# A change to a kernel

A Trainium2 kernel in Tile. Each change is traced through the code before it is run; then its result is given, and at the end why.

## The inputs

From the reference program:

~~~python
D_MODEL = 1024
BATCH = 1
SEQ = 1024
DEPTH = 1
D_MIX = D_MODEL
D_SSM = D_MIX // 2
SSM_GROUP = 16
N_SSM_GROUPS = D_SSM // SSM_GROUP
SSM_STATE = 64
N_DIR = 2
D_FOURIER = D_MIX - D_SSM
N_FOURIER_HEADS = 4
FOURIER_HEAD_DIM = D_FOURIER // N_FOURIER_HEADS
D_FF = 2816
CONV_WIDTH = 3
RMS_EPS = 1e-6
DT_MIN = 1e-3
DT_MAX = 1e-1
kernel_name = "hymba_style_s5_fnet_convffn_encoder"
_drawn_inputs = setup_inputs
def setup_inputs(seed: int = 0) -> dict:
    key = jax.random.key(seed)
    ks = jax.random.split(key, 24)
    f32 = jnp.float32
    G, P, H = N_SSM_GROUPS, SSM_STATE, SSM_GROUP
    def nrm(k, shape, scale):
        return jax.random.normal(k, shape, f32) * scale
    x = jax.random.normal(ks[0], (BATCH, SEQ, D_MODEL), f32)
    g_mix = 1.0 + nrm(ks[1], (DEPTH, D_MODEL), 0.02)
    w_in = nrm(ks[2], (DEPTH, D_MODEL, D_MIX), D_MODEL ** -0.5)
    ssm_lam_re = -0.5 * jnp.exp(nrm(ks[3], (DEPTH, N_DIR, G, P), 0.05))
    n_idx = jnp.arange(P, dtype=f32)
    ssm_lam_im = math.pi * n_idx + nrm(ks[4], (DEPTH, N_DIR, G, P), 0.01)
    ssm_log_dt = jax.random.uniform(ks[5], (DEPTH, N_DIR, G), f32,
                                    math.log(DT_MIN), math.log(DT_MAX))
    b_scale = (2.0 * H) ** -0.5
    ssm_b_re = nrm(ks[6], (DEPTH, N_DIR, G, P, H), b_scale)
    ssm_b_im = nrm(ks[7], (DEPTH, N_DIR, G, P, H), b_scale)
    c_scale = P ** -0.5
    ssm_c_re = nrm(ks[8], (DEPTH, N_DIR, G, H, P), c_scale)
    ssm_c_im = nrm(ks[9], (DEPTH, N_DIR, G, H, P), c_scale)
    ssm_d = nrm(ks[10], (DEPTH, D_SSM), 1.0)
    w_glu = nrm(ks[11], (DEPTH, D_SSM, D_SSM), D_SSM ** -0.5)
    b_glu = nrm(ks[12], (DEPTH, D_SSM), 0.02)
    w_fourier = nrm(ks[13], (DEPTH, N_FOURIER_HEADS, FOURIER_HEAD_DIM, FOURIER_HEAD_DIM),
                    FOURIER_HEAD_DIM ** -0.5)
    w_out = nrm(ks[14], (DEPTH, D_MIX, D_MODEL), D_MIX ** -0.5)
    g_ffn = 1.0 + nrm(ks[15], (DEPTH, D_MODEL), 0.02)
    w_up = nrm(ks[16], (DEPTH, D_MODEL, 2 * D_FF), D_MODEL ** -0.5)
    conv_w = nrm(ks[17], (DEPTH, CONV_WIDTH, 2 * D_FF), CONV_WIDTH ** -0.5)
    conv_b = nrm(ks[18], (DEPTH, 2 * D_FF), 0.02)
    w_down = nrm(ks[19], (DEPTH, D_FF, D_MODEL), D_FF ** -0.5)
    g_final = 1.0 + nrm(ks[20], (D_MODEL,), 0.02)
    return {
        "x": x, "g_mix": g_mix, "w_in": w_in,
        "ssm_lam_re": ssm_lam_re, "ssm_lam_im": ssm_lam_im, "ssm_log_dt": ssm_log_dt,
        "ssm_b_re": ssm_b_re, "ssm_b_im": ssm_b_im, "ssm_c_re": ssm_c_re, "ssm_c_im": ssm_c_im,
        "ssm_d": ssm_d, "w_glu": w_glu, "b_glu": b_glu, "w_fourier": w_fourier,
        "w_out": w_out, "g_ffn": g_ffn, "w_up": w_up, "conv_w": conv_w, "conv_b": conv_b,
        "w_down": w_down, "g_final": g_final,
    }
def setup_inputs(seed=0):
    import zlib
    import numpy as np
    out = dict(_drawn_inputs(seed))
    spreads = {}
    factors = {'g_mix': 4.707,
     'ssm_lam_re': 8.0,
     'b_glu': 8.0,
     'g_ffn': 4.033,
     'conv_b': 4.046,
     'g_final': 2.95}
    for name, (base, spread) in spreads.items():
        noise = np.random.default_rng([zlib.crc32(name.encode()), seed]).standard_normal(out[name].shape)
        drawn = base * np.exp(spread * noise) if base else spread * noise
        out[name] = __import__('jax').numpy.asarray(drawn.astype(out[name].dtype))
    for name, factor in factors.items():
        out[name] = (out[name] * factor).astype(out[name].dtype)
    return out
~~~

## The kernel

This version passes the check below. Parts that the changes do not touch are left out, as marked.

~~~python
import math
from contextlib import ExitStack
import numpy as np
import concourse.bass as bass
import concourse.tile as tile
from concourse import mybir
from concourse.masks import make_identity
from concourse._compat import with_exitstack
F32 = mybir.dt.float32
F32R = mybir.dt.float32r
I32 = mybir.dt.int32
AF = mybir.ActivationFunctionType
ALU = mybir.AluOpType
PSUM = bass.MemoryType.PSUM
DRAM = bass.MemoryType.DRAM
P = 128
L = 1024
D = 1024
NS = 8
NCH = 128
D_FF = 2816
NFF = D_FF // P
# ... lines 23 to 31 stand in the diff
    shape[axis] = n
    return ap.broadcast_to(shape)
@with_exitstack
def encoder_block(
    ctx: ExitStack,
    tc: tile.TileContext,
    x, g_mix, w_in, lam_re, lam_im, log_dt, b_re, b_im, c_re, c_im,
    d_skip, w_glu, b_glu, w_four, w_out, g_ffn, w_up, conv_w, conv_b,
    w_down, g_final, hdft, dtab, alt, dmask, out,
    dbg=None,
):
    nc = tc.nc
    V, A, PE, GP = nc.vector, nc.scalar, nc.tensor, nc.gpsimd
    ps = ctx.enter_context(tc.tile_pool(name="ps", bufs=4, space=PSUM))
    dram = ctx.enter_context(tc.tile_pool(name="dram", bufs=1, space=DRAM))
    const = ctx.enter_context(tc.tile_pool(name="const", bufs=1))
    outer = ctx.enter_context(tc.tile_pool(name="outer", bufs=1))
    chain = {}
    last_mm = [None]
    def bank(name):
        return ps.tile([P, 512], F32, name=name, tag="bank_a")
    def bank2(name):
        return ps.tile([P, 512], F32, name=name, tag="bank_b")
    def after(ins, prev):
        tc.add_manual_dep(
            ins.ins, prev.ins.name,
            mybir.DependencyInfo(mybir.DependencyClass.NoSync, mybir.DependencyReason.DATA),
            reason="issue order",
        )
    def mm(o, lhsT, rhs, start, stop, key=None):
        i = PE.matmul(o, lhsT, rhs, start=start, stop=stop)
        last_mm[0] = i
        if key is not None:
            if key in chain:
                after(i, chain[key])
            chain[key] = i
        return i
    def t4(name, dt=F32, shape=(P, 1024)):
        return outer.tile(list(shape), dt, name=name, tag="t4", bufs=NT4)
    ident = const.tile([P, P], F32, name="ident")
    make_identity(nc, ident)
    def gbc(src, t, prev=None):
        i = nc.sync.dma_start(t, src.partition_broadcast(P))
        if prev is not None:
            after(i, prev)
        GP.tensor_scalar(t, t, -1.0 / 8192.0, None, ALU.mult)
        return t
    def split(dst_hi, dst_lo, src):
        A.activation(dst_hi, src, AF.Copy)
        return V.tensor_sub(dst_lo, src, dst_hi.bitcast(F32))
    st_chain = []
    def st_load(i):
# ... lines 84 to 101 stand in the diff
        y = const.tile([P, 1], F32, name=name + "_y", tag="rs_y", bufs=2)
        t = const.tile([P, 1], F32, name=name + "_t", tag="rs_t", bufs=2)
        V.tensor_scalar(y.bitcast(I32), v.bitcast(I32), -0.5, float(0x5F3759DF), ALU.mult, ALU.add)
        for c in (-3.0, -12.0, -768.0):
            V.scalar_tensor_tensor(t, y, v, y, ALU.mult, ALU.mult)
            V.scalar_tensor_tensor(y, t, c, y, ALU.add, ALU.mult)
        return y
    def normed(src, gb, name, alloc):
        ss = const.tile([P, 1], F32, name=name + "_ss", tag="ss", bufs=2)
        hg = alloc(name + "_hg")
        xs = alloc(name + "_xs")
        GP.tensor_mul(hg, src, gb)
        A.activation(xs, src, AF.Square, accum_out=ss)
        r = rstd_of(ss, name)
        return hg, xs, r
    def norm_transpose(src, gb, s, xh, xl, name):
        hg, xs, r = normed(src, gb, name, t4)
        V.tensor_scalar(xs, hg, r, None, ALU.mult)
        for hf in range(2):
            pt = bank2(f"{name}_pt{hf}")
            for k in range(4):
                PE.transpose(pt[:, k * P:(k + 1) * P], xs[:, (4 * hf + k) * P:(4 * hf + k + 1) * P], ident)
            pv = pt.rearrange("p (k t) -> p k t", k=4)
            oh = xh[:, 4 * hf:4 * hf + 4, s * P:(s + 1) * P]
            ol = xl[:, 4 * hf:4 * hf + 4, s * P:(s + 1) * P]
            A.activation(oh, pv, AF.Copy)
            last = V.tensor_sub(ol, pv, oh.bitcast(F32))
        return last
    def proj(w, xh, xl, name):
        p0 = bank(name + "_a")
        p1 = bank(name + "_b")
        pp = (p0, p1)
# ... lines 134 to 140 stand in the diff
    ov = out.rearrange("o (c s) d -> (o s) c d", s=NS)
    gm = gbc(g_mix[0], t4("gm"))
    xh = outer.tile([P, 8, L], F32R, name="xh", tag="x32", bufs=2)
    xl = outer.tile([P, 8, L], F32R, name="xl", tag="x32", bufs=2)
    for s in range(NS):
        xr = t4(f"xr{s}")
        nc.sync.dma_start(xr, xv[s])
# ... lines 148 to 157 stand in the diff
    ldt = sp.tile([G, 2], F32, name="ldt")
    nc.sync.dma_start(ldt, log_dt[0].rearrange("d g -> g d"))
    V.tensor_copy(prow[:, 2].rearrange("g (d p) -> g d p", d=2), bc(ldt, 2, 64))
    pp = bank2("pp")
    for i in range(3):
        PE.transpose(pp[:, i * G:(i + 1) * G], prow[:, i], ident[:G, :G])
# ... lines 164 to 186 stand in the diff
        n = q(name + "_n")
        V.tensor_scalar(n, zc, 1.4426950408889634, MAGIC, ALU.mult, ALU.add)
        V.tensor_scalar(n, n, MAGIC, None, ALU.subtract)
        r = q(name + "_r")
        V.scalar_tensor_tensor(r, n, -0.693145751953125, zc, ALU.mult, ALU.add)
        V.scalar_tensor_tensor(r, n, -1.42860682030941723212e-6, r, ALU.mult, ALU.add)
        p = q(name + "_p")
        V.tensor_scalar(p, r, 1.0 / 5040.0, None, ALU.mult)
        for k in (6, 5, 4, 3, 2, 1):
            V.scalar_tensor_tensor(p, p, 1.0 / math.factorial(k), r, ALU.add, ALU.mult)
# ... lines 197 to 206 left out
    er = exp_acc(av, "er")
# ... lines 208 to 225 left out
    sn = q("sn")
    V.tensor_scalar(sn, zz, 1.0 / math.factorial(13), None, ALU.mult)
    for k in (11, 9, 7, 5, 3):
        c = (1.0 if k % 4 == 1 else -1.0) / math.factorial(k)
        V.scalar_tensor_tensor(sn, sn, c, zz, ALU.add, ALU.mult)
    V.scalar_tensor_tensor(sn, sn, 1.0, rr, ALU.add, ALU.mult)
    V.tensor_mul(sn, sn, sg)
    cs = q("cs")
    V.tensor_scalar(cs, zz, -1.0 / math.factorial(14), None, ALU.mult)
    for k in (12, 10, 8, 6, 4, 2):
# ... lines 236 to 262 stand in the diff
    V.tensor_mul(d2, lim, lim)
    V.tensor_add(den, den, d2)
    rec = q("rec")
    V.reciprocal(rec, den)
    V.tensor_mul(d2, den, rec)
    V.tensor_scalar(d2, d2, -1.0, 2.0, ALU.mult, ALU.add)
    V.tensor_mul(rec, rec, d2)
    qr = q("qr")
    V.tensor_mul(qr, lre, rec)
# ... lines 272 to 281 stand in the diff
    V.tensor_mul(r8, r8, r8)
    ec, es = cs, sn
    for j in range(3):
        e2, s2 = q(f"e2_{j}"), q(f"s2_{j}")
        cmul(V, e2, s2, ec, es, ec, es, ta[:, 0], tb[:, 0])
        ec, es = e2, s2
    V.tensor_mul(ta[:, 0], ec, ec)
    V.tensor_mul(tb[:, 0], es, es)
    V.tensor_add(ta[:, 0], ta[:, 0], tb[:, 0])
    V.tensor_scalar(ta[:, 0], ta[:, 0], -0.5, 1.5, ALU.mult, ALU.add)
    V.tensor_mul(ec, ec, ta[:, 0])
# ... lines 293 to 340 stand in the diff
    def w_in_u(ct):
        pa = w_in_tile(ct)
        ut = t4(f"ut{ct}")
        for n in range(2):
            A.activation(ut[:, n * 512:(n + 1) * 512], pa[n], AF.Copy)
        nc.sync.dma_start(udr[ct * P:(ct + 1) * P].rearrange("a s c -> a (s c)"), ut)
    def w_in_v(h):
        pa = w_in_tile(4 + h)
        vts[h] = t4(f"vt{h}")
        for n in range(2):
# ... lines 351 to 417 stand in the diff
        GP.memset(dd[96:128], 0.0)
        nc.sync.dma_start(dd[112:128], kb[0:16])
        ds_ = q(f"ds{ct}", (P, 8, 16), tag="ds", bufs=1)
        nc.sync.dma_start(ds_[96:128].rearrange("p g h -> p (g h)"), d_skip[0, ct * P:(ct + 1) * P].partition_broadcast(32))
# ... lines 422 to 470 stand in the diff
            o = py[:, g * P:(g + 1) * P]
            m = mm(o, cts[ct].u[:, NG * sb + g], cts[ct].tm[:, :, NG * sb + g], start=True, stop=False, key=f"py{b}")
            if g == 0 and b + 1 < NB and hasattr(bs[b + 1], "s_last"):
                after(m, bs[b + 1].s_last)
            for i in range(2):
# ... lines 476 to 483 stand in the diff
        for hf in range(2):
            pt = bank2(f"pyt{ct}_{hf}")
            for t in range(4):
# ... lines 487 to 515 stand in the diff
    NT = 2 * 2 * NTAB
    tab = fw[:, 0:NT].rearrange("p (t a n) -> p t a n", t=2, a=2)
# ... lines 518 to 532 stand in the diff
    nc.sync.dma_start(hd, hdft)
    wf = t4("wf", shape=(P, 4, 128))
    nc.sync.dma_start(wf, w_four[0].rearrange("h c d -> c h d"))
    m12 = t4("m12", shape=(P, 2, 4, 128))
    for i in range(2):
        pm = bank(f"pm{i}")
        PE.matmul(pm, hd[:, i], wf.rearrange("p h d -> p (h d)"), start=True, stop=True)
        A.activation(m12[:, i].rearrange("p h d -> p (h d)"), pm, AF.Copy)
# ... lines 541 to 548 stand in the diff
        cb = t4(f"cb{h}", shape=(P, 4, 8, 32))
        for qq, (o, op) in enumerate(((ve, ALU.add), (ve, ALU.subtract), (vo, ALU.subtract), (vo, ALU.add))):
            V.tensor_tensor(cb[:, qq, 1:8], o[:, 1:8, 0:32], o[:, 7:0:-1, 63:31:-1], op)
# ... lines 552 to 555 left out
        V.tensor_copy(cb[:, 3, 0, 0:1], vo[:, 0, 32:33])
        V.tensor_copy(a256[:, h:h + 1], ve[:, 0, 32:33])
        for half in range(2):
            pb = bank(f"pq{h}_{half}")
            pbv = pb.rearrange("p (q a d) -> p q a d", q=2, a=2)
# ... lines 561 to 571 left out
        for par in range(2):
            col = (0, 514)[par]
            ne = (258, 256)[par]
            pe_ = bank(f"pe{h}_{par}")
            po_ = bank(f"po{h}_{par}")
            qe, qo = (0, 2) if par == 0 else (1, 3)
            for dst, qq, c0, n in ((po_, qo, col + ne, 256), (pe_, qe, col, ne)):
                first = True
                for a in range(2):
                    for pi, ti in ((0, 0), (0, 1), (1, 0)):
                        last = a == 1 and pi == 1 and not (par == 0 and dst is pe_)
                        mm(dst[:, :n], pq[:, pi, qq, a], tab[:, ti, a, c0:c0 + n], start=first, stop=last)
                        first = False
# ... lines 585 to 591 stand in the diff
            if par == 0:
                V.tensor_add(y[:, 6:0:-2, 127:63:-1], ev[:, 1:4], ot[:, 1:4])
                V.tensor_add(y[:, 0, 127:64:-1], ev[:, 0, 1:64], ot[:, 0, 1:64])
                V.tensor_copy(y[:, 0, 64:65], pe_[:, 256:257])
            else:
                V.tensor_add(y[:, 7::-2, 127:63:-1], ev, ot)
        four_end = split(yf[:, h, 0], yf[:, h, 1], y.rearrange("p s c -> p (s c)"))
# ... lines 599 to 623 stand in the diff
    nc.sync.dma_start(crow[0:NFF * 2, 3], conv_b[0].rearrange("(j p) -> j p", p=P))
    brow = t4("brow", shape=(4, P))
    nc.sync.dma_start(brow, b_glu[0].rearrange("(j p) -> j p", p=P))
    pc = bank("pc")
    for k in range(4):
        PE.transpose(pc[:, k * 44:(k + 1) * 44], crow[0:44, k], ident[:44, :44])
    PE.transpose(pc[:, 176:180], brow, ident[:4, :4])
    cw = const.tile([P, 180], F32, name="cw")
    V.tensor_copy(cw, pc[:, :180])
    hs_, h_dma = [], []
    for s in range(NS):
        ht = t4(f"h{s}")
        h_dma.append(nc.sync.dma_start(ht, xv[s]))
        after(h_dma[s], four_end if s < 3 else s5_end)
        hs_.append(ht)
# ... lines 639 to 657 stand in the diff
                first = False
        hv = hs_[s][:, n * 512:(n + 1) * 512]
        V.tensor_add(hv, hv, po)
    def yf_k(k, i):
        return yf[:, k, i]
# ... lines 663 to 691 stand in the diff
        for n in range(2):
            w_out_rows(ys_k, wo[n], s, n)
# ... lines 694 to 702 stand in the diff
            A.activation(cv[:, i * 512:(i + 1) * 512], a[i], AF.Identity, bias=b, scale=w1)
        def tap(lo, hi, src, w):
            V.scalar_tensor_tensor(cv[:, lo:hi], src, w, cv[:, lo:hi], ALU.mult, ALU.add)
        tap(128, 640, a[0], w0)
        tap(0, 384, a[0][:, 128:512], w2)
        tap(896, 1023, a[0][:, 1:128], w2)
        tap(640, 1024, a[1][:, 0:384], w0)
        tap(1, 128, a[1][:, 384:511], w0)
# ... lines 711 to 719 stand in the diff
        A.activation(cg, cg, AF.Gelu_apprx_tanh)
# ... lines 721 to 730 stand in the diff
            for n in range(2):
                pd = bank2(f"pd{s}_{n}")
# ... lines 733 to 745 stand in the diff
    pend = None
    for gr in range(NGR):
        cur_ = [up_pair(gr * GS)]
        if pend is not None:
            down(pend, False)
        for i in range(1, GS):
            cur_.append(up_pair(gr * GS + i))
        pend = cur_
    down(pend, True)
_INS = ['x', 'g_mix', 'w_in', 'ssm_lam_re', 'ssm_lam_im', 'ssm_log_dt', 'ssm_b_re', 'ssm_b_im', 'ssm_c_re',
# ... lines 756 to 762 left out
def _constants():
# ... lines 764 to 781 left out
    dtab = np.ascontiguousarray(np.stack([hi, lo], axis=1), np.float32).reshape(128, -1)
# ... lines 783 to 785 left out
def kernel(**inputs):
# ... lines 787 to 794 left out
    for name, a in feeds:
        arrays[f"in_{name}_dram"] = a
        args.append(nc.dram_tensor(f"in_{name}_dram", a.shape, _mybir.dt.from_np(a.dtype), kind="ExternalInput").ap())
    for i, (shape, dtype) in enumerate(_OUTS):
        dt = _mybir.dt.from_np(_np.dtype(dtype))
        args.append(nc.dram_tensor(f"out_{i}_dram", shape, dt, kind="ExternalOutput").ap())
# ... lines 801 to 804 left out
~~~

## The check

Each version is built for the chip and then run in the instruction-level simulator with its race detector on. The run must end, and the outputs must be finite and agree with the reference within bounds. A version can fail by a data race, a semaphore race, a deadlock, NaN or inf, wrong values, a read of memory that it has not written, or a refusal by the build. The simulator fills memory that was never written with NaN and refuses most reads of bytes that still belong to an earlier tile. Tile gives a tile its slot at its first write; tiles of one tag take their slots in the order in which the code first writes them, while other ready work may be reordered; a deadlock over slots is found when the kernel is built. The race detector takes semaphore waits and drains, with what follows from them, as order. Queue order serves between TensorE's matmuls and transposes, except in the row-tile case below; on another engine it does not order a compute instruction's write after an earlier compute instruction's read, whatever the distance. It also counts as data races, when nothing orders them, two engines on one PSUM bank and 32-partition quadrant, reads included; two matmuls from different row tiles of one tiling mode into one bank and quadrant; and two Pool instructions in which different Q7 cores both read or both write the same 16 partitions, the cores being counted from each operand's start partition. A wait on an engine's compute instruction covers its earlier compute instructions. Most reads of SBUF or PSUM bytes last written under another tensor's name are refused, padding included.

## Change 1, to the kernel above

~~~diff
--- before.py
+++ after.py
@@ -23,9 +23,13 @@
 G = 32
 EPS = 1e-6
 MAGIC = 12582912.0
-LA = 2
+LA = 4
+NBM = 5
+NTM = 1
+NWP = 5
+NSPLIT = 9
 NTAB = 1026
-NT4 = 16
+NT4 = 9
 def bc(ap, axis, n):
     ap = ap.unsqueeze(axis)
     shape = list(ap.shape)
@@ -84,18 +88,17 @@
         if st_chain:
             after(i, st_chain[-1])
         st_chain.append(i)
-    def load_split(src, shape, name, w=None):
-        st = outer.tile([P, 1024], F32, name=name + "_st", tag="st", bufs=2)
-        sv = st
-        if len(shape) == 2:
-            sv = st.rearrange("p (a b) -> p a b", a=shape[0])
+    def load_split(src, a, name, w=None):
+        st = outer.tile([P, 512], F32, name=name + "_st", tag="st", bufs=3)
+        sv = st.rearrange("p (a b) -> p a b", a=a) if a > 1 else st
         st_load(nc.sync.dma_start(sv, src))
         if w is None:
-            w = outer.tile([P, 2, 1024], F32R, name=name, tag="wp", bufs=3)
+            w = outer.tile([P, 2, 512], F32R, name=name, tag="wp", bufs=NWP)
         split(w[:, 0], w[:, 1], st)
-        if len(shape) == 2:
-            return w.rearrange("p t (a b) -> p t a b", a=shape[0])
-        return w
+        return w.rearrange("p t (a b) -> p t a b", a=a) if a > 1 else w
+    def load_cols(src, c0, name):
+        v = src[:, c0:c0 + P].rearrange("(k p) c -> p k c", p=P)
+        return [load_split(v[:, 4 * i:4 * i + 4], 4, f"{name}_{i}") for i in range(2)]
     def rstd_of(ss, name):
         v = const.tile([P, 1], F32, name=name + "_v", tag="rs_v", bufs=2)
         V.tensor_scalar(v, ss, 1.0 / D, EPS, ALU.mult, ALU.add)
@@ -134,7 +137,7 @@
         for k in range(8):
             for wi, xx in ((0, xh), (0, xl), (1, xh)):
                 for n in range(2):
-                    mm(pp[n], w[:, wi, k], xx[:, k, n * 512:(n + 1) * 512],
+                    mm(pp[n], w[k // 4][:, wi, k % 4], xx[:, k, n * 512:(n + 1) * 512],
                        start=(k == 0 and wi == 0 and xx is xh), stop=(k == 7 and wi == 1))
         return pp
     xv = x[0].rearrange("(c s) d -> s c d", s=NS)
@@ -148,10 +151,13 @@
         norm_transpose(xr, gm, s, xh, xl, f"n1_{s}")
     s5 = tc.tile_pool(name="s5", bufs=1)
     sp = s5.__enter__()
-    def q(name, shape=(P, G), dt=F32, tag="q", bufs=18):
+    def q(name, shape=(P, G), dt=F32, tag="q", bufs=13):
         return sp.tile(list(shape), dt, name=name, tag=tag, bufs=bufs)
     def keep(name, shape=(P, G), dt=F32):
         return sp.tile(list(shape), dt, name=name)
+    NG = 2
+    NB = G // NG
+    W = 130
     prow = t4("prow", shape=(G, 3, P))
     nc.sync.dma_start(prow[:, 0].rearrange("g (d p) -> g d p", d=2), lam_re[0].rearrange("d g p -> g d p"))
     nc.sync.dma_start(prow[:, 1].rearrange("g (d p) -> g d p", d=2), lam_im[0].rearrange("d g p -> g d p"))
@@ -164,23 +170,19 @@
     prm = keep("prm", (P, 3, G))
     V.tensor_copy(prm.rearrange("p a g -> p (a g)"), pp[:, :3 * G])
     lre, lim = prm[:, 0], prm[:, 1]
-    raw = keep("raw", (P, 4, 16, G))
+    rawb = keep("rawb", (P, 16, NB, 2, NG))
+    rawc = keep("rawc", (P, 16, NB, 2, NG))
     for ai, src in enumerate((b_re, b_im, c_re, c_im)):
         pb = bank2(f"praw{ai}")
         pbv = pb.rearrange("p (h g) -> p h g", h=16)
-        rt = outer.tile([G, 2048], F32, name=f"raw{ai}", tag="wp", bufs=3)
-        if ai < 2:
-            nc.sync.dma_start(rt.rearrange("g (d n) -> g d n", d=2), src[0].rearrange("d g p h -> g d (p h)"))
-            rv = rt.rearrange("g (n h) -> g h n", h=16)
-        else:
-            r4 = rt.rearrange("g (h d p) -> g h d p", h=16, d=2)
-            for d in range(2):
-                nc.sync.dma_start(r4[:, :, d], src[0, d])
-            rv = rt.rearrange("g (h n) -> g h n", h=16)
-        for h in range(16):
-            PE.transpose(pbv[:, h], rv[:, h], ident[:G, :G])
-        A.activation(raw[:, ai], pbv, AF.Copy, scale=(-1.0 if ai == 3 else 1.0))
-    br, bi, cr, cin = (raw[:, i] for i in range(4))
+        for d in range(2):
+            rt = t4(f"raw{ai}_{d}", shape=(G, 1024))
+            nc.sync.dma_start(rt, src[0, d].rearrange("g a b -> g (a b)"))
+            rv = rt.rearrange("g (p h) -> g h p", h=16) if ai < 2 else rt.rearrange("g (h p) -> g h p", h=16)
+            for h in range(16):
+                PE.matmul(pbv[d * 64:(d + 1) * 64, h], rv[:, h], ident[:G, :G], start=True, stop=True)
+        dst = (rawb, rawc)[ai // 2][:, :, :, ai % 2]
+        A.activation(dst, pb.rearrange("p (h b g) -> p h b g", h=16, b=NB), AF.Copy, scale=(-1.0 if ai == 3 else 1.0))
     def exp_acc(z, name):
         zc = q(name + "_zc")
         V.tensor_scalar(zc, z, -104.0, 100.0, ALU.max, ALU.min)
@@ -236,27 +238,20 @@
         c = (1.0 if k % 4 == 0 else -1.0) / math.factorial(k)
         V.scalar_tensor_tensor(cs, cs, c, zz, ALU.add, ALU.mult)
     V.scalar_tensor_tensor(cs, cs, 1.0, sg, ALU.add, ALU.mult)
-    pwr = q("pwr", (P, 9, G), tag="t2", bufs=4)
-    pwi = q("pwi", (P, 9, G), tag="t2", bufs=4)
-    V.memset(pwr[:, 0], 1.0)
-    V.memset(pwi[:, 0], 0.0)
-    V.tensor_mul(pwr[:, 1], er, cs)
-    V.tensor_mul(pwi[:, 1], er, sn)
-    ta = q("w8a", (P, 8, G), tag="t2", bufs=4)
-    tb = q("w8b", (P, 8, G), tag="t2", bufs=4)
-    def cmul(eng, outr, outi, ar, ai, br_, bi_, ta, tb, tc_=None, td=None):
-        first = eng.tensor_mul(ta, ar, br_)
+    pw = t4("pw", shape=(P, 4, 8, G))
+    pwr, pwi, ta, tb = (pw[:, i] for i in range(4))
+    V.tensor_mul(pwr[:, 0], er, cs)
+    V.tensor_mul(pwi[:, 0], er, sn)
+    def cmul(eng, outr, outi, ar, ai, br_, bi_, ta, tb):
+        eng.tensor_mul(ta, ar, br_)
         eng.tensor_mul(tb, ai, bi_)
         eng.tensor_sub(outr, ta, tb)
-        ta = tc_ if tc_ is not None else ta
-        tb = td if td is not None else tb
         eng.tensor_mul(ta, ar, bi_)
         eng.tensor_mul(tb, ai, br_)
         eng.tensor_add(outi, ta, tb)
-        return first
     for n in (1, 2, 4):
-        cmul(V, pwr[:, n + 1:2 * n + 1], pwi[:, n + 1:2 * n + 1], pwr[:, 1:n + 1], pwi[:, 1:n + 1],
-             bc(pwr[:, n], 1, n), bc(pwi[:, n], 1, n), ta[:, :n], tb[:, :n])
+        cmul(V, pwr[:, n:2 * n], pwi[:, n:2 * n], pwr[:, 0:n], pwi[:, 0:n],
+             bc(pwr[:, n - 1], 1, n), bc(pwi[:, n - 1], 1, n), ta[:, :n], tb[:, :n])
     den = q("den")
     V.tensor_mul(den, lre, lre)
     d2 = q("d2")
@@ -272,10 +267,10 @@
     qi = q("qi")
     V.scalar_tensor_tensor(qi, lim, -1.0, rec, ALU.mult, ALU.mult)
     lm1 = q("lm1")
-    V.tensor_scalar(lm1, pwr[:, 1], -1.0, None, ALU.add)
+    V.tensor_scalar(lm1, pwr[:, 0], -1.0, None, ALU.add)
     fr = q("fr")
     fi = q("fi")
-    cmul(V, fr, fi, lm1, pwi[:, 1], qr, qi, ta[:, 0], tb[:, 0])
+    cmul(V, fr, fi, lm1, pwi[:, 0], qr, qi, ta[:, 0], tb[:, 0])
     r8 = keep("r8")
     V.tensor_mul(r8, er, er)
     V.tensor_mul(r8, r8, r8)
@@ -293,48 +288,54 @@
     V.tensor_mul(es, es, ta[:, 0])
     ecn = q("ecn")
     V.tensor_scalar(ecn, es, -1.0, None, ALU.mult)
-    gsr = keep("gsr", (P, 8, G))
-    gsi = keep("gsi", (P, 8, G))
-    pcr = keep("pcr", (P, 8, G))
-    pci = keep("pci", (P, 8, G))
-    for lo_, hi_, gsl, psl in (
-        (0, 64, slice(7, None, -1), slice(1, 9)),
-        (64, 128, slice(0, 8), slice(8, 0, -1)),
+    gst = keep("gst", (P, 8, NB, 3, NG))
+    pst = keep("pst", (P, 8, NB, 3, NG))
+    w1t = keep("w1t", (P, NB, 2, NG, 16))
+    w2t = keep("w2t", (P, NB, 3, NG, 8))
+    def part(a, i):
+        return a[:, :, :, i]
+    def grp(a):
+        return a.rearrange("p s (b g) -> p s b g", g=NG)
+    for lo_, hi_, gsl, gout, g0, psl in (
+        (0, 64, slice(6, None, -1), slice(0, 7), 7, slice(0, 8)),
+        (64, 128, slice(0, 7), slice(1, 8), 0, slice(7, None, -1)),
     ):
         h = slice(lo_, hi_)
-        cmul(V, gsr[h], gsi[h], pwr[h, gsl], pwi[h, gsl], bc(fr[h], 1, 8), bc(fi[h], 1, 8), ta[h], tb[h])
-        cmul(V, pcr[h], pci[h], pwr[h, psl], pwi[h, psl], bc(ec[h], 1, 8), bc(ecn[h], 1, 8), ta[h], tb[h])
+        cmul(V, part(gst, 0)[h, gout], part(gst, 1)[h, gout], grp(pwr[h, gsl]), grp(pwi[h, gsl]),
+             grp(bc(fr[h], 1, 7)), grp(bc(fi[h], 1, 7)), grp(ta[h, :7]), grp(tb[h, :7]))
+        for i, f in ((0, fr), (1, fi)):
+            V.tensor_copy(part(gst, i)[h, g0], f[h].rearrange("p (b g) -> p b g", g=NG))
+        cmul(V, part(pst, 0)[h], part(pst, 1)[h], grp(pwr[h, psl]), grp(pwi[h, psl]),
+             grp(bc(ec[h], 1, 8)), grp(bc(ecn[h], 1, 8)), grp(ta[h]), grp(tb[h]))
+    V.tensor_copy(part(gst, 2), part(gst, 0))
+    V.tensor_copy(part(pst, 2), part(pst, 0))
     V.tensor_scalar(es[64:128], es[64:128], -1.0, None, ALU.mult)
-    w1r = keep("w1r", (P, G, 16))
-    w1i = keep("w1i", (P, G, 16))
-    w2r = keep("w2r", (P, G, 8))
-    w2i = keep("w2i", (P, G, 8))
+    def pair(a):
+        return a.rearrange("p (b g) -> p b g", g=NG)
     cur = (ec, es)
-    for wr, wi, lv in ((w1r, w1i, 4), (w2r, w2i, 3)):
-        GP.memset(wr[:, :, 0], 1.0)
-        GP.memset(wi[:, :, 0], 0.0)
+    for wt_, lv in ((w1t, 4), (w2t, 3)):
+        wr, wi = wt_[:, :, 0], wt_[:, :, 1]
+        GP.memset(wr[:, :, :, 0], 1.0)
+        GP.memset(wi[:, :, :, 0], 0.0)
         for j in range(lv):
             n = 1 << j
-            tw1 = q(f"tw1_{lv}_{j}", (P, G, 8), tag="t3", bufs=2)
-            tw2 = q(f"tw2_{lv}_{j}", (P, G, 8), tag="t3", bufs=2)
-            cmul(GP, wr[:, :, n:2 * n], wi[:, :, n:2 * n], wr[:, :, :n], wi[:, :, :n],
-                 bc(cur[0], 2, n), bc(cur[1], 2, n), tw1[:, :, :n], tw2[:, :, :n])
+            tw = q(f"tw{lv}_{j}", (P, 2, NB, NG, 8), tag="t3", bufs=1)
+            cmul(GP, wr[:, :, :, n:2 * n], wi[:, :, :, n:2 * n], wr[:, :, :, :n], wi[:, :, :, :n],
+                 bc(pair(cur[0]), 3, n), bc(pair(cur[1]), 3, n), tw[:, 0, :, :, :n], tw[:, 1, :, :, :n])
             nx = (q(f"wc_{lv}_{j}"), q(f"ws_{lv}_{j}"))
             cmul(V, nx[0], nx[1], cur[0], cur[1], cur[0], cur[1], ta[:, 1], tb[:, 1])
             cur = nx
+    GP.tensor_copy(w2t[:, :, 2], w2t[:, :, 0])
     dmk = keep("dmk", (P, 16))
     nc.sync.dma_start(dmk[96:128], dmask)
-    NG = 4
-    W = 130
-    sdr = keep("sdr", (P, NG, W))
-    sdi = keep("sdi", (P, NG, W))
-    srr = keep("srr", (P, NG, W))
-    cbr = keep("cbr", (P, NG, 2, 16))
-    cbi = keep("cbi", (P, NG, 2, 16))
-    for t in (sdr, sdi, srr, cbr, cbi):
+    scd = keep("scd", (P, 2, NG, W))
+    scr = keep("scr", (P, 2, NG, W))
+    cbr = keep("cbr", (P, 8, 2, 16))
+    cbi = keep("cbi", (P, 8, 2, 16))
+    for t in (scd, scr, cbr, cbi):
         GP.memset(t, 0.0)
     def w_in_tile(ct):
-        w = load_split(w_in[0][:, ct * P:(ct + 1) * P].rearrange("(k p) c -> p k c", p=P), (8, P), f"win{ct}")
+        w = load_cols(w_in[0], ct * P, f"win{ct}")
         return proj(w, xh, xl, f"pin{ct}")
     udr = dram.tile([512, NS, NCH], F32, name="udr")
     vts = [None] * 4
@@ -351,67 +352,56 @@
             A.activation(vts[h][:, n * 512:(n + 1) * 512], pa[n], AF.Copy)
     class Batch:
         pass
-    NB = G // NG
     bs = [Batch() for _ in range(NB)]
     cts = [Batch() for _ in range(4)]
     def load_u(ct):
-        u = t4(f"u{ct}", shape=(P, 8, NCH))
+        u = sp.tile([P, 8, NCH], F32, name=f"u{ct}", tag="u", bufs=2)
         for s in range(NS):
-            i = nc.sync.dma_start(
+            nc.sync.dma_start(
                 u[s * 16:(s + 1) * 16],
                 udr[ct * P:(ct + 1) * P, s].rearrange("(g h) c -> h g c", h=16),
             )
         cts[ct].u = u
-    def prep(b):
-        c, ct, sb = bs[b], b // 2, b % 2
-        gs = slice(NG * b, NG * b + NG)
-        def gview(a):
-            return bc(a[:, :, gs].rearrange("p s g -> p g s"), 3, 16)
-        def hview(a):
-            return bc(a[:, :, gs].rearrange("p h g -> p g h"), 2, 8)
-        def tq(name):
-            return q(name, (P, NG, 8, 16), tag="t2", bufs=4)
-        bt = t4(f"bt{b}", shape=(P, 2, NG, 8, 16))
-        first = cmul(V, bt[:, 0], bt[:, 1], gview(gsr), gview(gsi), hview(br), hview(bi), tq(f"b1_{b}"), tq(f"b2_{b}"))
-        if b >= LA:
-            after(first, bs[b - LA].s_last)
-        c.bm = t4(f"bm{b}", shape=(P, 2, NG, P))
-        for i in range(2):
-            pt = bank2(f"pbm{b}_{i}")
-            for g in range(NG):
-                PE.transpose(pt[:, g * P:(g + 1) * P], bt[:, i, g].rearrange("p s h -> p (s h)"), ident)
-            A.activation(c.bm[:, i].rearrange("p g n -> p (g n)"), pt, AF.Copy)
-        for dst, src in ((cbr, cr), (cbi, cin)):
+    def t2(name):
+        return q(name, (P, 2 * NG * P), tag="t2", bufs=2)
+    def prep_ct(ct):
+        for dst, i in ((cbr, 0), (cbi, 1)):
             for d in range(2):
                 hs = slice(64 * d, 64 * d + 64)
-                GP.tensor_copy(dst[hs, :, d], src[hs, :, gs].rearrange("p h g -> p g h"))
+                GP.tensor_copy(
+                    dst[hs, :, d].rearrange("p (b g) h -> p b g h", g=NG),
+                    rawc[hs, :, 4 * ct:4 * ct + 4, i].rearrange("p h b g -> p b g h"))
+        cts[ct].kf = q(f"kf{ct}", (P, 8, 16), tag="kf", bufs=2)
+        cts[ct].kb = q(f"kb{ct}", (P, 8, 16), tag="kb", bufs=2)
+    def slots(a, b, swap=0):
+        return bc(a[:, :, b, swap:swap + 2].rearrange("p s i g -> p (i g) s"), 3, 16)
+    def heads(a, b):
+        return bc(a[:, :, b].rearrange("p h i g -> p (i g) h"), 2, 8)
+    def prep(b):
+        c, ct, sb = bs[b], b // 4, b % 4
+        if sb == 0:
+            prep_ct(ct)
+        bt = q(f"bt{b}", (P, 2, NG, 8, 16), tag="bt", bufs=1)
+        for i, op in ((0, ALU.subtract), (1, ALU.add)):
+            m = t2(f"b{b}_{i}").rearrange("p (n s h) -> p n s h", n=2 * NG, s=8)
+            V.tensor_mul(m, slots(gst, b, i), heads(rawb, b))
+            V.tensor_tensor(bt[:, i], m[:, 0:NG], m[:, NG:2 * NG], op)
+        c.bm = q(f"bm{b}", (P, 2, NG, P), tag="bm", bufs=NBM)
+        pt = bank2(f"pbm{b}")
+        btv = bt.rearrange("p i g s h -> p (i g) (s h)")
+        for n in range(2 * NG):
+            PE.transpose(pt[:, n * P:(n + 1) * P], btv[:, n], ident)
+        A.activation(c.bm.rearrange("p i g n -> p (i g n)"), pt, AF.Copy)
         pk = bank2(f"pk{b}")
         for g in range(NG):
             for i, cc in ((0, cbr), (1, cbi)):
-                mm(pk[:, g * 32:(g + 1) * 32], bt[:, i, g].rearrange("p s h -> p (s h)"),
-                   cc[:, g].rearrange("p d h -> p (d h)"), start=(i == 0), stop=(i == 1), key=f"pk{b}")
+                mm(pk[:, g * 32:(g + 1) * 32], btv[:, i * NG + g],
+                   cc[:, NG * sb + g].rearrange("p d h -> p (d h)"), start=(i == 0), stop=(i == 1), key=f"pk{b}")
         pkv = pk[:, :NG * 32].rearrange("p (g d h) -> p g d h", g=NG, d=2)
-        if sb == 0:
-            cts[ct].kf = q(f"kf{ct}", (P, 8, 16), tag="kf", bufs=1)
-            cts[ct].kb = q(f"kb{ct}", (P, 8, 16), tag="kb", bufs=1)
         A.activation(cts[ct].kf[:, NG * sb:NG * sb + NG], pkv[:, :, 0], AF.Copy)
         A.activation(cts[ct].kb[:, NG * sb:NG * sb + NG], pkv[:, :, 1], AF.Copy)
-        c.wt = t4(f"wt{b}", shape=(P, 2, NG, 8, 16))
-        c1, c2 = (q(f"w{i}_{b}", (P, NG, 8, 16), tag="t3", bufs=2) for i in range(2))
-        first = cmul(GP, c.wt[:, 0], c.wt[:, 1], bc(w1r[:, gs], 2, 8), bc(w1i[:, gs], 2, 8),
-                     bc(w2r[:, gs], 3, 16), bc(w2i[:, gs], 3, 16), c1, c2)
-        if b >= LA:
-            after(first, bs[b - LA].s_last)
-        c.cm = t4(f"cm{b}", shape=(P, 2, NG, 8, 16))
-        c1, c2 = (q(f"c{i}_{b}", (P, NG, 8, 16), tag="t3", bufs=2) for i in range(2))
-        first = GP.tensor_mul(c1, gview(pcr), hview(cr))
-        if b >= LA:
-            after(first, bs[b - LA].s_last)
-        GP.tensor_mul(c2, gview(pci), hview(cin))
-        GP.tensor_add(c.cm[:, 0], c1, c2)
-        GP.tensor_mul(c1, gview(pcr), hview(cin))
-        GP.tensor_mul(c2, gview(pci), hview(cr))
-        GP.tensor_sub(c.cm[:, 1], c1, c2)
+        if sb == 3:
+            toeplitz(ct)
     def toeplitz(ct):
         kf, kb = cts[ct].kf, cts[ct].kb
         dd = q(f"dd{ct}", (P, 8, 16), tag="dd", bufs=1)
@@ -422,49 +412,62 @@
         V.tensor_mul(ds_[96:128], ds_[96:128], bc(dmk[96:128], 1, 8))
         V.tensor_add(dd[96:128], dd[96:128], ds_[96:128])
         V.tensor_add(kf[96:128], kf[96:128], dd[96:128])
-        tm = t4(f"tm{ct}", shape=(P, 8, 8, 16))
+        tm = q(f"tm{ct}", (P, 8, 8, 16), tag="tm", bufs=NTM)
         for t in range(8):
             nc.sync.dma_start(tm[0:16 * (t + 1), t], kf[16 * (7 - t):128])
             if t < 7:
                 nc.sync.dma_start(tm[16 * (t + 1):128, t], kb[16:16 * (8 - t)])
         cts[ct].tm = tm
+    def tables(b):
+        c = bs[b]
+        c.wt = q(f"wt{b}", (P, 2, NG, 8, 16), tag="wt", bufs=2)
+        for i, op in ((0, ALU.subtract), (1, ALU.add)):
+            m = q(f"w{b}_{i}", (P, 2 * NG, 8, 16), tag="t3", bufs=1)
+            GP.tensor_mul(m, bc(w1t[:, b].rearrange("p i g n -> p (i g) n"), 2, 8),
+                          bc(w2t[:, b, i:i + 2].rearrange("p i g n -> p (i g) n"), 3, 16))
+            GP.tensor_tensor(c.wt[:, i], m[:, 0:NG], m[:, NG:2 * NG], op)
+        c.cm = q(f"cm{b}", (P, 2, NG, 8, 16), tag="cm", bufs=2)
+        for i in range(2):
+            m = q(f"c{b}_{i}", (P, 2 * NG, 8, 16), tag="t3", bufs=1)
+            GP.tensor_mul(m, slots(pst, b, i), heads(rawc, b))
+            if i == 0:
+                GP.tensor_add(c.cm[:, 0], m[:, 0:NG], m[:, NG:2 * NG])
+            else:
+                GP.tensor_sub(c.cm[:, 1], m[:, NG:2 * NG], m[:, 0:NG])
     def states(b):
-        c, ct, sb = bs[b], b // 2, b % 2
-        gs = slice(NG * b, NG * b + NG)
-        psr, psi = bank2(f"psr{b}"), bank2(f"psi{b}")
-        for g in range(NG):
-            for i, pt in ((0, psr), (1, psi)):
-                c.s_last = PE.matmul(pt[:, g * P:(g + 1) * P], c.bm[:, i, g], cts[ct].u[:, NG * sb + g], start=True, stop=True)
-        sr = psr.rearrange("p (g c) -> p g c", g=NG)
-        si = psi.rearrange("p (g c) -> p g c", g=NG)
-        wr = c.wt[:, 0].rearrange("p g j i -> p g (j i)")
-        wi = c.wt[:, 1].rearrange("p g j i -> p g (j i)")
-        def cq(name):
-            return q(name, (P, NG, NCH), tag="t2", bufs=4)
-        c1, c2 = cq(f"r1_{b}"), cq(f"r2_{b}")
-        V.tensor_mul(c1, sr, wr)
-        V.tensor_mul(c2, si, wi)
-        V.tensor_add(sdr[:, :, 1:129], c1, c2)
-        c1, c2 = cq(f"r3_{b}"), cq(f"r4_{b}")
-        V.tensor_mul(c1, si, wr)
-        V.tensor_mul(c2, sr, wi)
-        V.tensor_sub(sdi[:, :, 1:129], c1, c2)
-        A.activation(srr[:, :, 1:129], bc(r8[:, gs], 2, NCH), AF.Copy)
-        so = q(f"so{b}", (P, 2, 2 + NG * W), tag="so", bufs=1)
-        rf = srr.rearrange("p g w -> p (g w)")
-        n = NG * W
-        for i, sd in enumerate((sdr, sdi)):
-            df = sd.rearrange("p g w -> p (g w)")
-            V.tensor_tensor_scan(so[0:64, i, 2:2 + n], rf[0:64], df[0:64], 0.0, ALU.mult, ALU.add)
-            V.tensor_tensor_scan(so[64:128, i, n - 1::-1], rf[64:128, ::-1], df[64:128, ::-1], 0.0, ALU.mult, ALU.add)
-        xr_ = so[:, 0, 2:2 + n].rearrange("p (g w) -> p g w", g=NG)[:, :, :NCH]
-        xi_ = so[:, 1, 2:2 + n].rearrange("p (g w) -> p g w", g=NG)[:, :, :NCH]
-        c.yy = t4(f"yy{b}", shape=(P, 2, NG, NCH))
-        cmul(V, c.yy[:, 0], c.yy[:, 1], xr_, xi_, wr, wi, cq(f"u1_{b}"), cq(f"u2_{b}"), cq(f"u3_{b}"), cq(f"u4_{b}"))
+        c, ct, sb = bs[b], b // 4, b % 4
+        pst_ = bank2(f"ps{b}")
+        for i in range(2):
+            for g in range(NG):
+                n = i * NG + g
+                c.s_last = PE.matmul(pst_[:, n * P:(n + 1) * P], c.bm[:, i, g], cts[ct].u[:, NG * sb + g],
+                                     start=True, stop=True)
+        A.activation(scr[:, :, :, 1:129], bc(bc(r8[:, NG * b:NG * b + NG], 1, 2), 3, NCH), AF.Copy)
+        sv = pst_.rearrange("p (i g c) -> p i g c", i=2, g=NG)
+        wv = c.wt.rearrange("p i g j n -> p i g (j n)")
+        for i in range(2):
+            m = t2(f"r{b}_{i}").rearrange("p (i g c) -> p i g c", i=2, g=NG)
+            V.tensor_mul(m, sv, wv if i == 0 else wv[:, ::-1])
+            if i == 0:
+                V.tensor_add(scd[:, 0, :, 1:129], m[:, 0], m[:, 1])
+            else:
+                V.tensor_sub(scd[:, 1, :, 1:129], m[:, 1], m[:, 0])
+        n = 2 * NG * W
+        so = q(f"so{b}", (P, 2 + n), tag="so", bufs=1)
+        rf = scr.rearrange("p i g w -> p (i g w)")
+        df = scd.rearrange("p i g w -> p (i g w)")
+        V.tensor_tensor_scan(so[0:64, 2:2 + n], rf[0:64], df[0:64], 0.0, ALU.mult, ALU.add)
+        V.tensor_tensor_scan(so[64:128, n - 1::-1], rf[64:128, ::-1], df[64:128, ::-1], 0.0, ALU.mult, ALU.add)
+        xs = so[:, 2:2 + n].rearrange("p (i g w) -> p i g w", i=2, g=NG)[:, :, :, :NCH]
+        c.yy = q(f"yy{b}", (P, 2, NG, NCH), tag="yy", bufs=2)
+        for i, op in ((0, ALU.subtract), (1, ALU.add)):
+            m = t2(f"x{b}_{i}").rearrange("p (i g c) -> p i g c", i=2, g=NG)
+            V.tensor_mul(m, xs, wv if i == 0 else wv[:, ::-1])
+            V.tensor_tensor(c.yy[:, i], m[:, 0], m[:, 1], op)
     def outputs(b):
-        c, ct, sb = bs[b], b // 2, b % 2
+        c, ct, sb = bs[b], b // 4, b % 4
         if sb == 0:
-            cts[ct].ys = t4(f"ys{ct}", shape=(P, 8, 8, 16))
+            cts[ct].ys = q(f"ys{ct}", (P, 8, 8, 16), tag="ys", bufs=1)
         ys = cts[ct].ys
         py = bank2(f"py{b}")
         for g in range(NG):
@@ -476,8 +479,8 @@
                 mm(o, c.yy[:, i, g], c.cm[:, i, g].rearrange("p t h -> p (t h)"),
                    start=False, stop=(i == 1), key=f"py{b}")
         A.activation(ys[:, :, NG * sb:NG * sb + NG].rearrange("p t g h -> p g t h"),
-                     py.rearrange("p (g t h) -> p g t h", g=NG, t=8), AF.Copy)
-        if sb == 1:
+                     py[:, :NG * P].rearrange("p (g t h) -> p g t h", g=NG, t=8), AF.Copy)
+        if sb == 3:
             gelu_out(ct)
     def gelu_out(ct):
         z = t4(f"z{ct}")
@@ -487,29 +490,29 @@
                 PE.transpose(pt[:, t * P:(t + 1) * P], cts[ct].ys[:, 4 * hf + t].rearrange("p g h -> p (g h)"), ident)
             A.activation(z[:, hf * 512:(hf + 1) * 512], pt, AF.Gelu_apprx_tanh)
         cts[ct].z = z
+    def s5_step(b):
+        if b + LA < NB:
+            prep(b + LA)
+        if b + 1 < NB:
+            tables(b + 1)
+        states(b)
+        if b > 0:
+            outputs(b - 1)
     w_in_u(0)
     load_u(0)
+    for b in range(LA):
+        prep(b)
+    tables(0)
     w_in_u(1)
     load_u(1)
-    prep(0)
-    prep(1)
-    toeplitz(0)
-    states(0)
-    prep(2)
-    states(1)
-    outputs(0)
-    prep(3)
-    toeplitz(1)
-    states(2)
-    outputs(1)
-    states(3)
-    outputs(2)
-    for h in range(4):
-        w_in_v(h)
     w_in_u(2)
     load_u(2)
     w_in_u(3)
     load_u(3)
+    for b in range(NSPLIT):
+        s5_step(b)
+    for h in range(4):
+        w_in_v(h)
     w_in_end = last_mm[0]
     fw = outer.tile([P, 8192], F32R, name="fw", tag="x32", bufs=2)
     yf = outer.tile([P, 4, 2, L], F32R, name="yf", tag="x32", bufs=2)
@@ -518,15 +521,15 @@
     pq = fw[:, NT:NT + 2048].rearrange("p (t q a d) -> p t q a d", t=2, q=4, a=2)
     p256 = fw[0:1, NT + 2048:NT + 3072].rearrange("p (t h d) -> p t h d", t=2, h=4)
     altr = fw[0:1, NT + 3072:NT + 3072 + 258]
-    for c in range(5):
-        n = min(1024, NT - 1024 * c)
-        ft = outer.tile([P, 1024], F32, name=f"ft{c}", tag="st", bufs=2)
-        i = nc.sync.dma_start(ft[:, :n], dtab[:, 1024 * c:1024 * c + n])
+    for c in range(9):
+        n = min(512, NT - 512 * c)
+        ft = outer.tile([P, 512], F32, name=f"ft{c}", tag="st", bufs=3)
+        i = nc.sync.dma_start(ft[:, :n], dtab[:, 512 * c:512 * c + n])
         if c == 0:
             after(i, w_in_end)
         st_load(i)
-        A.activation(fw[:, 1024 * c:1024 * c + n], ft[:, :n], AF.Copy)
-    ft = outer.tile([P, 1024], F32, name="ft5", tag="st", bufs=2)
+        A.activation(fw[:, 512 * c:512 * c + n], ft[:, :n], AF.Copy)
+    ft = outer.tile([P, 512], F32, name="ft9", tag="st", bufs=3)
     st_load(nc.sync.dma_start(ft[0:1, :258], alt))
     A.activation(altr, ft[0:1, :258], AF.Copy)
     hd = t4("hd", shape=(P, 2, 128))
@@ -541,8 +544,8 @@
     a256 = const.tile([P, 4], F32, name="a256")
     for h in range(4):
         v = vts[h].rearrange("p (s c) -> p s c", s=NS)
-        ve = q(f"ve{h}", (P, 8, 64), tag="t2", bufs=4)
-        vo = q(f"vo{h}", (P, 8, 64), tag="t2", bufs=4)
+        vv = t4(f"vv{h}", shape=(P, 2, 8, 64))
+        ve, vo = vv[:, 0], vv[:, 1]
         for o, op in ((ve, ALU.add), (vo, ALU.subtract)):
             V.tensor_tensor(o[:, 1:8], v[:, 1:8, 0:64], v[:, 7:0:-1, 127:63:-1], op)
             V.tensor_tensor(o[:, 0, 1:64], v[:, 0, 1:64], v[:, 0, 127:64:-1], op)
@@ -585,7 +588,7 @@
                 if par == 0 and dst is pe_:
                     mm(dst[:, :n], p256[:, 0, h], altr, start=False, stop=False)
                     mm(dst[:, :n], p256[:, 1, h], altr, start=False, stop=True)
-            ot = q(f"ot{h}_{par}", (P, 4, 64), tag="t2", bufs=4)
+            ot = q(f"ot{h}_{par}", (P, 4, 64), tag="t2", bufs=2)
             A.activation(ot.rearrange("p s c -> p (s c)"), po_[:, :256], AF.Copy)
             ev = pe_[:, :256].rearrange("p (s c) -> p s c", s=4)
             V.tensor_sub(y[:, par::2, 0:64], ev, ot)
@@ -599,25 +602,25 @@
     zf = outer.tile([P, 4, 2, L], F32R, name="zf", tag="x32", bufs=2)
     def zsplit(ct):
         return split(zf[:, ct, 0], zf[:, ct, 1], cts[ct].z)
-    zsplit(0)
-    prep(4)
-    for b in range(4, NB):
-        if b + 1 < NB:
-            prep(b + 1)
-            if b % 2 == 0:
-                toeplitz(b // 2)
-        states(b)
-        outputs(b - 1)
-        if b == 4:
-            zsplit(1)
-        if b == 6:
-            zsplit(2)
+    pend_z = [ct for ct in range(4) if hasattr(cts[ct], "z")]
+    for ct in pend_z:
+        zsplit(ct)
+    for b in range(NSPLIT, NB):
+        s5_step(b)
+        for ct in range(3):
+            if ct not in pend_z and hasattr(cts[ct], "z"):
+                zsplit(ct)
+                pend_z.append(ct)
     outputs(NB - 1)
     s5_end = zsplit(3)
     s5.__exit__(None, None, None)
     fp = ctx.enter_context(tc.tile_pool(name="fp", bufs=1))
     def pg4(name):
-        return fp.tile([P, L], F32R, name=name, tag="pg", bufs=7)
+        return fp.tile([P, L], F32R, name=name, tag="pg", bufs=8)
+    def wd_tile(name):
+        return fp.tile([P, 2, 512], F32R, name=name, tag="wd", bufs=4)
+    def cv_tile(name):
+        return fp.tile([P, L], F32, name=name, tag="cv", bufs=4)
     crow = t4("crow", shape=(48, 4, P))
     for k in range(3):
         nc.sync.dma_start(crow[0:NFF * 2, k], conv_w[0, k].rearrange("(j p) -> j p", p=P))
@@ -639,19 +642,18 @@
     gf = gbc(g_ffn[0], t4("gf"), s5_end)
     def w_out_bottom():
         for n in range(2):
-            wo = [w_out_page(1, n, k2) for k2 in range(2)]
+            wo = [w_out_block(1, n, k) for k in range(4)]
             for s in range(NS):
                 w_out_rows(yf_k, wo, s, n)
-    def w_out_page(part, n, k2, dst=None):
-        r0 = part * 512 + k2 * 256
-        return load_split(w_out[0][r0:r0 + 256, n * 512:(n + 1) * 512].rearrange("(k p) c -> p k c", p=P),
-                          (2, 512), f"wo{part}_{n}_{k2}", dst)
+    def w_out_block(part, n, k, dst=None):
+        r0 = part * 512 + k * P
+        return load_split(w_out[0][r0:r0 + P, n * 512:(n + 1) * 512], 1, f"wo{part}_{n}_{k}", dst)
     def w_out_rows(yk, wo, s, n):
         po = bank(f"pwo{id(yk)}_{n}_{s}")
         first = True
         for k in range(4):
             for yi, wi in ((0, 0), (0, 1), (1, 0)):
-                i = mm(po, yk(k, yi)[:, s * P:(s + 1) * P], wo[k // 2][:, wi, k % 2], start=first,
+                i = mm(po, yk(k, yi)[:, s * P:(s + 1) * P], wo[k][:, wi], start=first,
                        stop=(k == 3 and yi == 1))
                 if first:
                     after(i, h_dma[s])
@@ -663,29 +665,27 @@
     def ys_k(k, i):
         return yss[k][i]
     w_out_bottom()
-    wg = [load_split(w_glu[0][kk_ * 256:(kk_ + 1) * 256].rearrange("(k p) c -> p k c", p=P), (2, 512), f"wg{kk_}")
-          for kk_ in range(2)]
+    wg = [load_split(w_glu[0][k * P:(k + 1) * P], 1, f"wg{k}") for k in range(4)]
     yss = []
     for m in range(4):
-        ysm = [pg4(f"ysm{m}_0"), pg4(f"ysm{m}_1") if m < 3 else t4(f"ysm{m}_1", F32R)]
+        ysm = [pg4(f"ysm{m}_0"), pg4(f"ysm{m}_1")]
         for n in range(2):
             pg = bank(f"pg{m}_{n}")
             ns_ = slice(n * 512, (n + 1) * 512)
             first = True
             for k in range(4):
                 for wi, zi in ((0, 0), (0, 1), (1, 0)):
-                    mm(pg, wg[k // 2][:, wi, k % 2, m * P:(m + 1) * P], zf[:, k, zi, ns_],
+                    mm(pg, wg[k][:, wi, m * P:(m + 1) * P], zf[:, k, zi, ns_],
                        start=first, stop=(k == 3 and wi == 1))
                     first = False
-            sgm = t4(f"sgm{m}_{n}", shape=(P, 512))
+            sgm = fp.tile([P, 512], F32, name=f"sgm{m}_{n}", tag="cv", bufs=4)
             A.activation(sgm, pg, AF.Sigmoid, bias=cw[:, 176 + m:177 + m])
-            zs = t4(f"zs{m}_{n}", shape=(P, 512))
+            zs = fp.tile([P, 512], F32, name=f"zs{m}_{n}", tag="cv", bufs=4)
             V.tensor_add(zs, zf[:, m, 0, ns_].bitcast(F32), zf[:, m, 1, ns_].bitcast(F32))
             V.tensor_mul(sgm, sgm, zs)
             split(ysm[0][:, ns_], ysm[1][:, ns_], sgm)
         yss.append(ysm)
-    wo = [[w_out_page(0, n, k2, fp.tile([P, 2, 1024], F32R, name=f"wot{n}_{k2}", tag="wd", bufs=2) if n else None)
-           for k2 in range(2)] for n in range(2)]
+    wo = [[w_out_block(0, n, k, wd_tile(f"wot{n}_{k}") if n else None) for k in range(4)] for n in range(2)]
     x2h = outer.tile([P, 8, L], F32R, name="x2h", tag="x32", bufs=2)
     x2l = outer.tile([P, 8, L], F32R, name="x2l", tag="x32", bufs=2)
     for s in range(NS):
@@ -694,9 +694,8 @@
         n2_end = norm_transpose(hs_[s], gf, s, x2h, x2l, f"n2_{s}")
     GS = 2
     NGR = NFF // GS
-    w_up_v = w_up[0].rearrange("(k p) c -> p k c", p=P)
     def conv(pp, ct, name):
-        cv = t4(name)
+        cv = cv_tile(name)
         a = [pp[i] for i in range(2)]
         w0, w1, w2, b = (cw[:, k * 44 + ct:k * 44 + ct + 1] for k in range(4))
         for i in range(2):
@@ -711,9 +710,9 @@
         tap(384, 896, a[1], w2)
         return cv
     def up_pair(j):
-        wg_ = load_split(w_up_v[:, :, j * P:(j + 1) * P], (8, P), f"wug{j}")
+        wg_ = load_cols(w_up[0], j * P, f"wug{j}")
         pg = proj(wg_, x2h, x2l, f"pug{j}")
-        wv_ = load_split(w_up_v[:, :, D_FF + j * P:D_FF + (j + 1) * P], (8, P), f"wuv{j}")
+        wv_ = load_cols(w_up[0], D_FF + j * P, f"wuv{j}")
         pv = proj(wv_, x2h, x2l, f"puv{j}")
         cg = conv(pg, j, f"cg{j}")
         cv = conv(pv, NFF + j, f"cv{j}")
@@ -721,10 +720,8 @@
         V.tensor_mul(cg, cg, cv)
         at = [pg4(f"act{j}_0"), pg4(f"act{j}_1")]
         split(at[0], at[1], cg)
-        st = outer.tile([P, 1024], F32, name=f"wd{j}_st", tag="st", bufs=2)
-        st_load(nc.sync.dma_start(st, w_down[0][j * P:(j + 1) * P]))
-        wd = fp.tile([P, 2, 1024], F32R, name=f"wd{j}", tag="wd", bufs=2)
-        split(wd[:, 0], wd[:, 1], st)
+        wd = [load_split(w_down[0][j * P:(j + 1) * P, n * 512:(n + 1) * 512], 1, f"wd{j}_{n}", wd_tile(f"wd{j}_{n}"))
+              for n in range(2)]
         return at, wd
     def down(acts, last):
         for s in range(NS):
@@ -733,13 +730,13 @@
                 first = True
                 for i, (at, wd) in enumerate(acts):
                     for ai, wi in ((0, 0), (0, 1), (1, 0)):
-                        mm(pd, at[ai][:, s * P:(s + 1) * P], wd[:, wi, n * 512:(n + 1) * 512],
+                        mm(pd, at[ai][:, s * P:(s + 1) * P], wd[n][:, wi],
                            start=first, stop=(i == len(acts) - 1 and ai == 1))
                         first = False
                 hv = hs_[s][:, n * 512:(n + 1) * 512]
                 V.tensor_add(hv, hv, pd)
             if last:
-                o, sq, r = normed(hs_[s], gl, f"n3_{s}", t4)
+                o, sq, r = normed(hs_[s], gl, f"n3_{s}", cv_tile)
                 A.activation(o, o, AF.Copy, scale=r)
                 nc.sync.dma_start(ov[s], o)
     gl = gbc(g_final, t4("gl"), n2_end)
~~~

### Trace

1. Hunks in order.
- Constants: LA 2→4, new NBM=5, NTM=1, NWP=5, NSPLIT=9; NT4 16→9, so tag "t4" has nine 4096 B slots.
- `load_split`/`load_cols`: "st" 3×2 KiB, "wp" 5×4 KiB; `proj` indexes `w[k // 4][:, wi, k % 4]`.
- S5 setup: "q" 13 slots, NG 2, NB 16; raw B/C through matmuls against `ident` into `rawb`/`rawc`; powers in one t4 tile `pw`; `gst`, `pst`, `w1t`, `w2t` packed with a third repeated part.
- `scd`/`scr` hold re and im together; `cbr`/`cbi` cover 8 groups.
- `prep`, `toeplitz`, `tables`, `states`, `outputs` re-cut; tiles moved from t4 to tags bt, bm, tm, wt, cm, yy, ys, u.
- `s5_step` schedule, split at 9.
- Fourier: `vv` in t4, 512-column `ft` loads.
- Tail: "pg" 8, "wd" 4, new "cv" 4; w_out, w_glu, w_down in 512-column blocks; the last `normed` uses `cv_tile`.

2. Raw transposes. `pbv[d * 64:(d + 1) * 64, h]` with lhsT [32, 64] and ident [32, 32] writes 64 partitions × 32 columns. Start partition 0 or 64 selects distinct quadrants. Each matmul has start=True and is complete in itself, so clearing the bank's bits harms no sum. Columns h·32+g match `"p (h b g)"` with 16·2=32. Sound.

3. Powers. `pwr[:, 0]` is now power 1. For n=1, 2, 4 the doubling writes 1; 2..3; 4..7, which gives powers 2; 3, 4; 5..8. Forward gst slots 0..6 take indices 6..0 (powers 7..1) and slot 7 takes `fr`/`fi` (power 0); backward mirrors it. pst takes powers 1..8 or 8..1. These equal the old tables.

4. Complex packing. For i=1, `slots(gst, b, 1)` picks (im, re) against (br, bi): gi·br + gr·bi, right. `wt` i=1 uses w2 parts (im, re): w1r·w2i + w1i·w2r, right. `cm` i=1 is m[2:4]−m[0:2] = pr·cin − pi·cr, as before. In `states`, r i=1 gives wi·sr and wr·si, subtracted as si·wr − sr·wi, as before.

5. Does one scan over four sequences leak? `scr` stays 0 at columns 0 and 129 of each 130-wide row, so each boundary multiplies the state by 0. n=520; `so` is 522 wide. The reverse scan writes 519..0 on partitions 64:128. The highest index read is 2+390+127=519. Columns 520 and 521 are never read there.

6. Slots in S5. At step 4, `prep(8)` needs the fifth bm slot: bm4..bm8 are live and bm3 was freed by `states(3)`. tm1 is first written at step 3 while tm0 is read until `outputs(3)`; those DMAs wait, and `outputs(3)` needs nothing from tm1. u2 likewise waits for `outputs(3)`, with `states(8)` its first user; u3 waits for `outputs(7)`, with `states(12)` its first user. cm(b+1) waits for `outputs(b-1)`, which needs `states(b)` but no later GP table. No cycle among these.

7. t4 in Fourier. After step 8, z0 and z1 are live, plus vt0..vt3 = 6. With hd, wf, m12 that is 9. For head 0: 6 + m12 + vv0 + cb0 = 9; vt0 and vv0 are then free for later tiles. Nine is tight but possible here, as far as the printed lines show.

8. Space in the S5 phase.
- outer: 36864+65536+6144+20480 = 129024.
- Persistent S5 tiles: prm 384, raws 8192, gst+pst 6144, w1t 4096, w2t 3072, dmk 64, scd+scr 4160, cbr+cbi 2048, r8 128, ldt 32 = 28320.
- Tagged S5 tiles: q 1664, t3 2048, u 8192, t2 4096, kf+kb 2048, bt 2048, bm 10240, dd+ds 1024, tm 4096, wt 4096, cm 4096, so 2112, yy 4096, ys 4096 = 53952.
- const: ident 512, cw 736, a256 32, eight small tiles 256 = 1536.
- Sum 212832, against about 208 KiB = 212992. It just fits on what is printed; left-out lines could add tiles, which cannot be decided here.
- The tail is 129024+65536+1536 = 196096, which fits.

9. t4 in the tail. `ht = t4(f"h{s}")` for s=0..7 takes 8 slots once crow and brow are gone. None is free before the end: `V.tensor_add(hv, hv, pd)` in `down` still updates each, and `normed(hs_[s], gl, ...)` reads each. `gf = gbc(g_ffn[0], t4("gf"), s5_end)` takes the ninth. Slots free: 9−9=0.

10. Who asks for a t4 slot next? ysm, sgm and zs were moved to fp tags, so the GLU asks for none. Then comes `n2_end = norm_transpose(hs_[s], gf, s, x2h, x2l, f"n2_{s}")`. Its body is printed whole and lies outside every hunk: `hg, xs, r = normed(src, gb, name, t4)`. So at s=0, `n2_0_hg` is a tenth t4 tile and `n2_0_xs` an eleventh.

11. Can any holder leave first? gf is read by `GP.tensor_mul(hg, src, gb)` for s=0..7, so its release needs the very hg that lacks a slot. h0 needs `down`, which needs `up_pair`, whose `proj` reads x2h/x2l, written only by `norm_transpose`. h1..h7 need the same. Before the change 16 slots left 7 beyond h and gf; now none. Reordering cannot help: hg_0 depends on gf, so gf holds its slot first, and all h tiles precede it in the tag's order. The cycle is closed.

12. Was the case perhaps covered by the new `cv_tile`? Of the `normed` calls, only the final one was changed to it, which settles gl + h0..h7 = 9 at the end, but not the second norm.

13. Remaining tail. pg: 8 ysm halves in 8 slots, later two groups of 4 act halves, fits. wd: four wot blocks plus four wp blocks for n=0, fits 4 and 5. A down group holds 4 wd tiles; `up_pair` of the next group waits for the pending `down`, and wd's first writes come after it for the second pair only. The first pair (gr=1) is written before `down(pend)` in code, yet that `down` does not depend on it, so it can drain.

14. Weighing: the arithmetic, the scan and the S5 slots hold. The space sum is close but fits. The demand for a tenth t4 slot at the second norm is certain on every schedule and would be found while slots are assigned at build. The forecast is a slot deadlock.

Verdict before the run: it deadlocks (chance of passing: 4 in 100).

### Result

The version deadlocked.

~~~text
DeadlockException: Deadlock detected!
Tile n2_0_hg_3520 (needed by I-3522, InstTensorTensor from kernel.py::116) is waiting for a slot of tag 't4' of pool 'outer' (bufs=9); all of that tag's slots are held by gf_2994, h0_2978, h1_2980, h2_2982, h3_2984, h4_2986, h5_2988, h6_2990, h7_2992.
Tile wug1_1_4127 (needed by I-4128, InstActivation from kernel.py::84) is waiting for a slot of tag 'wp' of pool 'outer' (bufs=5); all of that tag's slots are held by wug0_0_3968, wug0_1_3973, wug1_0_4122, wuv0_0_4028, wuv0_1_4033.
Tile wd1_0_st_4265 (needed by I-4266, InstDMACopy from kernel.py::94) is waiting for a slot of tag 'st' of pool 'outer' (bufs=3); all of that tag's slots are held by wug1_1_st_4125, wuv1_0_st_4180, wuv1_1_st_4185.
If the tiles on a line above must be live at the same time, raise bufs= for their tag or give some of them another tag.
  line 798, in kernel: with _tile.TileContext(nc) as tc:
~~~

## Trying a fix

Steps 9 to 11 found this fault: h0 to h7 and gf are the message's nine t4 holders, and n2_0_hg is the tenth claim. The wp and st lines follow from it, because proj needs x2h and x2l. The second norm's scratch needs another tag.

~~~diff
--- before.py
+++ after.py
@@ -118,6 +118,6 @@
         r = rstd_of(ss, name)
         return hg, xs, r
-    def norm_transpose(src, gb, s, xh, xl, name):
-        hg, xs, r = normed(src, gb, name, t4)
+    def norm_transpose(src, gb, s, xh, xl, name, alloc=t4):
+        hg, xs, r = normed(src, gb, name, alloc)
         V.tensor_scalar(xs, hg, r, None, ALU.mult)
         for hf in range(2):
@@ -692,5 +692,5 @@
         for n in range(2):
             w_out_rows(ys_k, wo[n], s, n)
-        n2_end = norm_transpose(hs_[s], gf, s, x2h, x2l, f"n2_{s}")
+        n2_end = norm_transpose(hs_[s], gf, s, x2h, x2l, f"n2_{s}", cv_tile)
     GS = 2
     NGR = NFF // GS
~~~

The second norm now draws two of the four cv slots per row tile; sgm and zs precede it and free theirs, and the convolutions follow. The t4 demand stays at h0 to h7 plus gf, then gl. No pool grows. The first norm keeps t4, since fp is not yet open. The remaining risk is a race or wrong values in the re-cut S5 code, which the build failure hid; the tail's wp, st and wd claims can drain. Chance of passing: 80 in 100.

The patched version passed the check.

The pass confirms that the nine `t4` slots suffice once the second norm's scratch lies in `cv`, and that no race or wrong value lay behind the deadlock in the simulator; the patched version was not run on a chip. The patch cures the fault. `NT4 = 9` and the rest of the change stay. This scratch now shares four `cv` slots with the GLU, convolution and final-norm tiles.

## Why change 1 failed

The deciding rule is that a tile waits until a slot of its tag is free, which the message states. No order of the ready work helps when every holder's release depends on the waiting tile.

With `NT4 = 16`, seven slots were left beyond the `h` tiles and `gf`; `ysm3_1`, then still a `t4` tile, held one of them, so the second norm could still find its two.

On a chip. The build stops while the instructions are being ordered, so no program exists and nothing reaches a chip.

The trace in hindsight. The forecast was right. Steps 9 to 11 decided it.

One false step. Step 1 says "`gst`, `pst`, `w1t`, `w2t` packed with a third repeated part"; `w1t` is `(P, NB, 2, NG, 16)`, with two parts. Step 4 and the 4096 B in step 8 use the right shape.

Step 8 recounts to 212832 B, just within about 208 KiB; it and step 7 rested partly on left-out lines. The patched version keeps those sizes and the order of the code, so its pass settles both doubts, and the slot order of steps 6 and 13, for the check.

To carry over. When a change cuts the slots of a shared tag, list every caller that still allocates from it, helpers outside the diff included. Count the long-lived holders at each such call, and ask whether any can be released without the tile being requested.
